# Rescheduling the parameter-row transposes and the coefficient setup of both layers around the first norm and the first projections

A Trainium2 kernel in raw Bass, reviewed for correctness before it was run.

## The reference

~~~python
import math
import jax, jax.numpy as jnp
from jax import lax
import numpy as np
D_MODEL = 1024
BATCH = 1
SEQ = 256
DEPTH = 2
CHUNK = 64
HEAD_DIM = 64
RWKV_HEADS = 8
SB_HEADS = 8
RWKV_W = RWKV_HEADS * HEAD_DIM
SB_W = SB_HEADS * HEAD_DIM
D_MIX = RWKV_W + SB_W
DECAY_RANK = 32
ICLR_RANK = 32
VRES_RANK = 32
GATE_RANK = 96
D_FF = 3584
N_EXPERTS = 8
TOP_K = 2
SB_BLOCK = 128
NORM_EPS = 1e-6
LNX_EPS = 64e-5
DECAY_SCALE = math.exp(-0.5)
kernel_name = 'hybrid_rwkv7_stickbreaking_moe_block'
def _rwkv_cols(has_vres):
    return 3 * RWKV_W + DECAY_RANK + ICLR_RANK + GATE_RANK + (VRES_RANK if has_vres else 0)
def _rmsnorm(x, g):
    xf = x.astype(jnp.float32)
    y = xf * lax.rsqrt(jnp.mean(xf * xf, axis=-1, keepdims=True) + NORM_EPS)
    return (y * g.astype(jnp.float32)).astype(x.dtype)
def _heads(t, n_heads):
    return t.reshape(t.shape[:-1] + (n_heads, t.shape[-1] // n_heads))
def _token_shift(p, mu):
    prev = jnp.pad(p, ((0, 0), (1, 0), (0, 0)))[:, :-1]
    return p + mu * (prev - p)
def _rwkv7_scan(r, w, k, v, z, b):
    def step(S, inp):
        r_t, w_t, k_t, v_t, z_t, b_t = inp
        Sz = jnp.einsum('bhvk,bhk->bhv', S, z_t)
        S = S * w_t[:, :, None, :] + Sz[..., None] * b_t[:, :, None, :] + v_t[..., None] * k_t[:, :, None, :]
        return S, jnp.einsum('bhvk,bhk->bhv', S, r_t)
    B, T, H, N = r.shape
    xs = (jnp.moveaxis(r, 1, 0), jnp.moveaxis(w, 1, 0), jnp.moveaxis(k, 1, 0),
          jnp.moveaxis(v, 1, 0), jnp.moveaxis(z, 1, 0), jnp.moveaxis(b, 1, 0))
    _, ys = lax.scan(step, jnp.zeros((B, H, N, N), jnp.float32), xs)
    return jnp.moveaxis(ys, 0, 1)
def _rwkv7_group(proj, p, v_first):
    f32 = jnp.float32
    has_vres = v_first is not None
    sizes = [RWKV_W] * 3 + [DECAY_RANK, ICLR_RANK, GATE_RANK] + ([VRES_RANK] if has_vres else [])
    parts = jnp.split(_token_shift(proj, p['mu']), [int(o) for o in np.cumsum(sizes)[:-1]], axis=-1)
    r, k, v, w_dn, a_dn, g_dn = parts[:6]
    decay = jnp.exp(-DECAY_SCALE * jax.nn.sigmoid((p['decay0'] + jnp.tanh(w_dn) @ p['decay_up']).astype(f32)))
    iclr = jax.nn.sigmoid((p['iclr0'] + a_dn @ p['iclr_up']).astype(f32))
    gate = (jax.nn.sigmoid(g_dn) @ p['gate_up']).astype(f32)
    if has_vres:
        v = v + (v_first - v) * jax.nn.sigmoid(p['vres0'] + parts[6] @ p['vres_up'])
    else:
        v_first = v
    r, k, v = r.astype(f32), k.astype(f32), v.astype(f32)
    kk = _heads(k * p['k_k'], RWKV_HEADS)
    kk = kk * lax.rsqrt(jnp.maximum(jnp.sum(kk * kk, axis=-1, keepdims=True), 1e-12))
    k = k * (1.0 + (iclr - 1.0) * p['k_a'])
    rh, kh, vh = _heads(r, RWKV_HEADS), _heads(k, RWKV_HEADS), _heads(v, RWKV_HEADS)
    wh, ah = _heads(decay, RWKV_HEADS), _heads(iclr, RWKV_HEADS)
    y = _rwkv7_scan(rh, wh, kh, vh, -kk, kk * ah)
    mean = jnp.mean(y, axis=-1, keepdims=True)
    var = jnp.mean(jnp.square(y - mean), axis=-1, keepdims=True)
    y = ((y - mean) * lax.rsqrt(var + LNX_EPS)).reshape(r.shape) * p['lnx_g'] + p['lnx_b']
    bonus = (jnp.sum(rh * kh * p['r_k'], axis=-1, keepdims=True) * vh).reshape(r.shape)
    return (y + bonus) * gate, v_first
def _stick_breaking(q, k, v):
    B, T, H, N = q.shape
    f32 = jnp.float32
    qh = jnp.transpose(q, (0, 2, 1, 3)).astype(f32) * (N ** -0.5)
    kh = jnp.transpose(k, (0, 2, 1, 3)).astype(f32)
    vh = jnp.transpose(v, (0, 2, 1, 3)).astype(f32)
    nb = T // SB_BLOCK
    q_blocks = jnp.transpose(qh.reshape(B, H, nb, SB_BLOCK, N), (2, 0, 1, 3, 4))
    kpos = jnp.arange(T)
    def block(args):
        qb, i = args
        qpos = i * SB_BLOCK + jnp.arange(SB_BLOCK)
        z = jnp.einsum('bhqd,bhkd->bhqk', qb, kh)
        mask = kpos[None, :] < qpos[:, None]
        log_keep = jnp.where(mask, jax.nn.log_sigmoid(-z), 0.0)
        between = lax.cumsum(log_keep, axis=3, reverse=True) - log_keep
        att = jnp.where(mask, jnp.exp(jax.nn.log_sigmoid(z) + between), 0.0)
        return jnp.einsum('bhqk,bhkd->bhqd', att, vh)
    o = lax.map(block, (q_blocks, jnp.arange(nb)))
    return jnp.transpose(o, (1, 0, 3, 2, 4)).reshape(B, T, H, N)
def _mixer(h, p, v_first):
    proj = h @ p['w_in']
    n_rwkv = p['mu'].shape[0]
    y_a, v_first = _rwkv7_group(proj[..., :n_rwkv], p, v_first)
    q, k, v = jnp.split(proj[..., n_rwkv:], 3, axis=-1)
    o = _stick_breaking(_heads(q, SB_HEADS), _heads(k, SB_HEADS), _heads(v, SB_HEADS))
    o = o * lax.rsqrt(jnp.mean(o * o, axis=-1, keepdims=True) + NORM_EPS)
    y_b = o.reshape(h.shape[:-1] + (SB_W,)) * p['sb_g']
    y = jnp.concatenate([y_a, y_b], axis=-1).astype(h.dtype) @ p['w_out']
    return y, v_first
def _swiglu(h, w_gate, w_up, w_down):
    return (jax.nn.silu(h @ w_gate) * (h @ w_up)) @ w_down
def _moe(h, router, w_gate, w_up, w_down):
    B, T, D = h.shape
    hf = h.reshape(B * T, D)
    logits = (hf @ router).astype(jnp.float32)
    top_v, top_i = lax.top_k(logits, TOP_K)
    gates = jax.nn.softmax(top_v, axis=-1)
    dense_gate = jnp.sum(jax.nn.one_hot(top_i, N_EXPERTS, dtype=jnp.float32) * gates[..., None], axis=1)
    dense_gate = dense_gate.astype(h.dtype)
    out = jnp.zeros_like(hf)
    for e in range(N_EXPERTS):
        out = out + dense_gate[:, e:e + 1] * _swiglu(hf, w_gate[e], w_up[e], w_down[e])
    return out.reshape(B, T, D)
def _gain(key, n):
    return 1.0 + 0.05 * jax.random.normal(key, (n,), jnp.float32)
def _normal(key, shape, scale):
    return scale * jax.random.normal(key, shape, jnp.float32)
def _init_layer(key, l):
    ks = jax.random.split(key, 24)
    has_vres = l > 0
    n_rwkv = _rwkv_cols(has_vres)
    s = '_' + str(l)
    p = {}
    p['mix_pre' + s] = _gain(ks[0], D_MODEL)
    p['w_in' + s] = _normal(ks[1], (D_MODEL, n_rwkv + 3 * SB_W), D_MODEL ** -0.5)
    p['mu' + s] = jax.random.uniform(ks[2], (n_rwkv,), jnp.float32)
    p['decay0' + s] = _normal(ks[3], (RWKV_W,), 1.0)
    p['decay_up' + s] = _normal(ks[4], (DECAY_RANK, RWKV_W), DECAY_RANK ** -0.5)
    p['iclr0' + s] = _normal(ks[5], (RWKV_W,), 0.5)
    p['iclr_up' + s] = _normal(ks[6], (ICLR_RANK, RWKV_W), ICLR_RANK ** -0.5)
    p['gate_up' + s] = _normal(ks[7], (GATE_RANK, RWKV_W), GATE_RANK ** -0.5)
    if has_vres:
        p['vres0' + s] = _normal(ks[8], (RWKV_W,), 0.5)
        p['vres_up' + s] = _normal(ks[9], (VRES_RANK, RWKV_W), VRES_RANK ** -0.5)
    p['k_k' + s] = 0.85 + _normal(ks[10], (RWKV_W,), 0.05)
    p['k_a' + s] = 1.0 + _normal(ks[11], (RWKV_W,), 0.05)
    p['r_k' + s] = _normal(ks[12], (RWKV_HEADS, HEAD_DIM), 0.1)
    p['lnx_g' + s] = _gain(ks[13], RWKV_W)
    p['lnx_b' + s] = _normal(ks[14], (RWKV_W,), 0.02)
    p['sb_g' + s] = _gain(ks[15], SB_W)
    p['w_out' + s] = _normal(ks[16], (D_MIX, D_MODEL), D_MIX ** -0.5)
    p['mix_post' + s] = _gain(ks[17], D_MODEL)
    p['ffn_pre' + s] = _gain(ks[18], D_MODEL)
    if l % 2 == 0:
        p['ff_gate' + s] = _normal(ks[19], (D_MODEL, D_FF), D_MODEL ** -0.5)
        p['ff_up' + s] = _normal(ks[20], (D_MODEL, D_FF), D_MODEL ** -0.5)
        p['ff_down' + s] = _normal(ks[21], (D_FF, D_MODEL), D_FF ** -0.5)
    else:
        p['router' + s] = _normal(ks[19], (D_MODEL, N_EXPERTS), D_MODEL ** -0.5)
        p['moe_gate' + s] = _normal(ks[20], (N_EXPERTS, D_MODEL, D_FF), D_MODEL ** -0.5)
        p['moe_up' + s] = _normal(ks[21], (N_EXPERTS, D_MODEL, D_FF), D_MODEL ** -0.5)
        p['moe_down' + s] = _normal(ks[22], (N_EXPERTS, D_FF, D_MODEL), D_FF ** -0.5)
    p['ffn_post' + s] = _gain(ks[23], D_MODEL)
    return p
def setup_inputs(seed: int = 0) -> dict:
    key = jax.random.key(seed)
    ks = jax.random.split(key, DEPTH + 1)
    params = {'x': jax.random.normal(ks[0], (BATCH, SEQ, D_MODEL), jnp.float32)}
    for l in range(DEPTH):
        params.update(_init_layer(ks[l + 1], l))
    return params
def reference(x,
              mix_pre_0, w_in_0, mu_0, decay0_0, decay_up_0, iclr0_0, iclr_up_0, gate_up_0,
              k_k_0, k_a_0, r_k_0, lnx_g_0, lnx_b_0, sb_g_0, w_out_0, mix_post_0,
              ffn_pre_0, ff_gate_0, ff_up_0, ff_down_0, ffn_post_0,
              mix_pre_1, w_in_1, mu_1, decay0_1, decay_up_1, iclr0_1, iclr_up_1, gate_up_1,
              vres0_1, vres_up_1,
              k_k_1, k_a_1, r_k_1, lnx_g_1, lnx_b_1, sb_g_1, w_out_1, mix_post_1,
              ffn_pre_1, router_1, moe_gate_1, moe_up_1, moe_down_1, ffn_post_1):
    layers = [
        dict(mix_pre=mix_pre_0, w_in=w_in_0, mu=mu_0, decay0=decay0_0, decay_up=decay_up_0,
             iclr0=iclr0_0, iclr_up=iclr_up_0, gate_up=gate_up_0, k_k=k_k_0, k_a=k_a_0,
             r_k=r_k_0, lnx_g=lnx_g_0, lnx_b=lnx_b_0, sb_g=sb_g_0, w_out=w_out_0,
             mix_post=mix_post_0, ffn_pre=ffn_pre_0, ffn=(ff_gate_0, ff_up_0, ff_down_0),
             ffn_post=ffn_post_0),
        dict(mix_pre=mix_pre_1, w_in=w_in_1, mu=mu_1, decay0=decay0_1, decay_up=decay_up_1,
             iclr0=iclr0_1, iclr_up=iclr_up_1, gate_up=gate_up_1, vres0=vres0_1, vres_up=vres_up_1,
             k_k=k_k_1, k_a=k_a_1, r_k=r_k_1, lnx_g=lnx_g_1, lnx_b=lnx_b_1, sb_g=sb_g_1,
             w_out=w_out_1, mix_post=mix_post_1, ffn_pre=ffn_pre_1,
             ffn=(router_1, moe_gate_1, moe_up_1, moe_down_1), ffn_post=ffn_post_1),
    ]
    v_first = None
    for l in range(DEPTH):
        p = layers[l]
        y, v_first = _mixer(_rmsnorm(x, p['mix_pre']), p, v_first)
        x = x + _rmsnorm(y, p['mix_post'])
        hn = _rmsnorm(x, p['ffn_pre'])
        f = _swiglu(hn, *p['ffn']) if l % 2 == 0 else _moe(hn, *p['ffn'])
        x = x + _rmsnorm(f, p['ffn_post'])
    return x
_drawn_inputs = setup_inputs
def setup_inputs(seed=0):
    import zlib
    import numpy as np
    out = dict(_drawn_inputs(seed))
    spreads = {}
    factors = {}
    for name, (base, spread) in spreads.items():
        noise = np.random.default_rng([zlib.crc32(name.encode()), seed]).standard_normal(out[name].shape)
        drawn = base * np.exp(spread * noise) if base else spread * noise
        out[name] = __import__('jax').numpy.asarray(drawn.astype(out[name].dtype))
    for name, factor in factors.items():
        out[name] = (out[name] * factor).astype(out[name].dtype)
    return out
~~~

## The kernel before

This version passed the check below.

Parts that the change does not touch are left out, as marked.

~~~python
import math
from contextlib import ExitStack
import numpy as np
import concourse.bass as bass
import concourse.mybir as mybir
F32, F32R, I32 = mybir.dt.float32, mybir.dt.float32r, mybir.dt.int32
ALU, ACT, AX = mybir.AluOpType, mybir.ActivationFunctionType, mybir.AxisListType
P = 128
TOK, D, F = 256, 1024, 3584
TT = TOK // P
KD = D // P
HD = 64
RW = 512
G = RW // P
NSB = 8
LO_WA, LO_G = 64, 96
RANK = 32
NE, BIG, SMALL, EXTRA = 8, 96, 64, 6
SEL = BIG + SMALL
COLS, SMALL_AT, LAST_AT = 24, 12, 24
MAX_PAIRS = NE // 2 + EXTRA
FB = 512
NB = F // FB
FT = 256
NF = F // FT
NC = TOK // HD
MID = HD // 2 - 1
LEVELS = 6
DECAY_SCALE = math.exp(-0.5)
NORM_EPS, LNX_EPS = 1e-6, 64e-5
MASKED = -1e30
EXP_LN_TABLE = 6
ROW = dict(mu=0, decay0=14, iclr0=18, vres0=22, k_k=26, k_a=30, r_k=34, lnx_g=38, lnx_b=42, sb_g=46,
           mix_pre=50, ffn_pre=58)
NROWS = 66
LAYER_INPUTS = ["mix_pre", "w_in", "mu", "decay0", "decay_up", "iclr0", "iclr_up", "gate_up", "k_k",
                "k_a", "r_k", "lnx_g", "lnx_b", "sb_g", "w_out", "mix_post", "ffn_pre"]
INPUTS = (["x"] + [n + "_0" for n in LAYER_INPUTS + ["ff_gate", "ff_up", "ff_down", "ffn_post"]]
          + [n + "_1" for n in LAYER_INPUTS + ["vres0", "vres_up", "router", "moe_gate", "moe_up",
                                               "moe_down", "ffn_post"]])
SIGNALS = """x_loaded params_loaded zeroed ident_ready consts cols_mm cols_ready coef_ready ups_zero ups_loaded
# ... lines 42 to 76 left out
def build(nc, a, out):
    with ExitStack() as ctx:
        s = {n: ctx.enter_context(nc.semaphore(n)) for n in SIGNALS}
        mw_loaded = [s["mw_loaded0"], s["mw_loaded1"]]
        bank = [ctx.enter_context(nc.psum_tensor(f"bank{i}", [P, 512], F32)) for i in range(8)]
# ... lines 82 to 110 left out
        gpost, = after(("gpost", [D], F32))
        ident, ones, neg_ones, heads1, heads64, iota1, eps = after(
            ("ident", [P], F32), ("ones", [P], F32), ("neg_ones", [P], F32), ("heads1", [P], F32),
            ("heads64", [P], F32), ("iota1", [P], F32), ("eps", [2], F32))
        cols0, cols1, coef0, coef1 = after(("cols0", [NROWS], F32), ("cols1", [NROWS], F32),
                                           ("coef0", [18], F32), ("coef1", [18], F32))
        carry, = after(("carry", [NC - 1, G, 2], F32))
# ... lines 118 to 175 left out
        assert top[0] <= nc.sbuf_usable_end, (top[0], nc.sbuf_usable_end)
        rows, cols, coef = [rows0, rows1], [cols0, cols1], [coef0, coef1]
        def L(name, l):
            return a[f"{name}_{l}"]
# ... lines 180 to 209 left out
        FIRST_BIG_BANKS = (3, 4)
        def first_big(j):
            return bank[FIRST_BIG_BANKS[j]][:, 0:4 * BIG].rearrange("p (k n) -> p k n", n=BIG)
        SCATTER_BANKS, LAST_BANKS, LAST_SEL_BANK = (2, 7, 3, 4), (2, 0, 3, 4), 1
# ... lines 214 to 228 left out
        NORM_BUSY, ROUTE_BUSY = (18, 21, 14, 3, 3), (19, 4)
# ... lines 230 to 235 left out
        def load_rows(eng, l):
            eng.wait_ge(s["zeroed"], l + 1)
            nl = width(l) - 3 * RW - LO_WA
            def row(name, count, ap):
                eng.dma_start(rows[l][ROW[name]:ROW[name] + count], ap).then_inc(s["params_loaded"], 16)
            row("mu", 12, L("mu", l)[0:3 * RW].rearrange("(r p) -> r p", p=P))
            eng.dma_start(rows[l][12:13, 0:LO_WA], L("mu", l)[3 * RW:3 * RW + LO_WA].unsqueeze(0)
                          ).then_inc(s["params_loaded"], 16)
            eng.dma_start(rows[l][13:14, 0:nl], L("mu", l)[3 * RW + LO_WA:width(l)].unsqueeze(0)
                          ).then_inc(s["params_loaded"], 16)
            for name in ("decay0", "iclr0", "k_k", "k_a", "lnx_g", "lnx_b", "sb_g") + ("vres0",) * l:
# ... lines 247 to 251 left out
        def _(sp):
# ... lines 253 to 332 left out
            def pair_loads(i, last, first):
# ... lines 334 to 351 left out
                for u in range(1, NB):
# ... lines 353 to 357 left out
                    load_columns("big_up_loaded", big_up, big[1], u)
                    if first and u == 1:
                        sp.wait_ge(s["table_ready"], 1)
                    if first or u > 1:
# ... lines 362 to 380 left out
        def _(pool):
# ... lines 382 to 389 left out
            for l in range(2):
                nc.gpsimd.memset(rows[l][:], 0.0).then_inc(s["zeroed"], 1)
            def zero_ups():
                for w in (up_dec, up_icl, up_gate, up_vres):
                    last = nc.gpsimd.memset(w[:], 0.0)
                last.then_inc(s["ups_zero"], 1)
            link(nc.gpsimd.memset(ident[:], 0.0))
            nc.gpsimd.affine_select(out=ident[:], in_=ident[:], compare_op=ALU.not_equal, fill=1.0,
                                    base=0, pattern=[[-1, P]], channel_multiplier=1
                                    ).then_inc(s["ident_ready"], 1)
# ... lines 400 to 468 left out
            pool.wait_ge(s["gate_done"], 2 * G)
            v1 = rkv[:, 8:12]
            link(nc.gpsimd.tensor_tensor(vdiff[:], vf[:], v1, ALU.subtract))
            link(nc.gpsimd.tensor_tensor(vdiff[:], vdiff[:], vr[:], ALU.mult))
            nc.gpsimd.tensor_tensor(v1, v1, vdiff[:], ALU.add).then_inc(s["v_ready"], 1)
            pool.wait_ge(s["v_ready"], 1)
            pool.dma_start(gpre[:], L("ffn_pre", 1).partition_broadcast(P)).then_inc(s["gpre_loaded"], 16)
            merges(1)
            load_post(3)
            pool.wait_ge(s["table_ready"], 1)
            nc.gpsimd.memset(acc[:], 0.0).then_inc(s["acc_added"], 4)
        @block.scalar
        def _(act):
            step = [0]
            def link(ins):
                step[0] += 1
                ins.then_inc(s["act_step"], 1)
                act.wait_ge(s["act_step"], step[0])
            def exp_ln_table():
                nc.scalar.add_instruction(mybir.InstLoadActFuncSet(
                    name=nc.get_next_instruction_name(), engine=mybir.EngineType.Activation,
                    act_func_set_id=EXP_LN_TABLE, ins=[], outs=[]))
            load_rows(act, 0)
            def columns(l):
                act.wait_ge(s["cols_mm"], l + 1)
                nc.scalar.copy(cols[l][:], bank[6 + l][:, 0:NROWS]).then_inc(s["cols_ready"], 1)
            exp_ln_table()
            columns(0)
            def root(done, t):
                link(nc.scalar.activation(rstd[:, t:t + 1], ms[:, t:t + 1], ACT.Ln))
                nc.scalar.activation(rstd[:, t:t + 1], rstd[:, t:t + 1], ACT.Exp, scale=-0.5
                                     ).then_inc(s[done], 1)
            def norm_tile(n, t):
                if n:
                    act.wait_ge(s["x_ready"], 2 * (n - 1) + t + 1)
                nc.scalar.activation(xn[:, t], x[:, t], ACT.Square, accum_out=ss[:, t:t + 1]
                                     ).then_inc(s["sq_done"], 1)
                act.wait_ge(s["ms_done"], 2 * n + t + 1)
                root("rstd_done", t)
            def norm(n):
                l, gain = n // 2, ROW["ffn_pre" if n % 2 else "mix_pre"]
                for k in range(KD):
                    if n != 1 and k // 2 % 2:
                        continue
                    act.wait_ge(s["xT_mm"], 4 * n + k // 2 + 1)
                    src = bank[k // 2][:, (k % 2) * TOK:(k % 2 + 1) * TOK]
                    dst = xT_hi[:, k] if n == 1 else xnT[:, k]
                    nc.scalar.activation(dst, src, ACT.Copy, scale=cols[l][:, gain + k:gain + k + 1]
                                         ).then_inc(s["xT_act"], 1)
            def mixer(l):
                def block_bank(b, m=P, n=TOK):
                    return bank[4 + b % 4][0:m, 0:n]
                def shift(b):
                    act.wait_ge(s["proj_mm"], 24 * l + b + 1)
                    m = P if b < 12 else low_m(l, b)
                    dst = rkv[:, b] if b < 8 else vtile(l, b - 8) if b < 12 else lw[0:m, b - 12]
                    nc.scalar.activation(dst, block_bank(b, m), ACT.Copy, scale=coef[l][0:m, b:b + 1]
                                         ).then_inc(s["shift_act"], 1)
                def copy(b):
                    act.wait_ge(s["proj_mm"], 24 * l + b + 1)
                    if b < 22:
                        nc.scalar.activation(sbqk[:, b - 14], block_bank(b), ACT.Copy,
                                             scale=HD ** -0.5 if b < 18 else 1.0
                                             ).then_inc(s["sb_copied"], 1)
                    else:
                        nc.scalar.copy(sbv[:, b - 22], block_bank(b, n=512)).then_inc(s["sb_copied"], 1)
                act.wait_ge(s["coef_ready"], 2)
                for b in range(14):
                    shift(b)
                act.wait_ge(s["shifted"], 14 * l + 13)
                nc.scalar.activation(lw[0:RANK, 0], lw[0:RANK, 0], ACT.Tanh).then_inc(s["lw_ready"], 1)
                act.wait_ge(s["shifted"], 14 * l + 14)
                nc.scalar.activation(lw[0:LO_G, 1], lw[0:LO_G, 1], ACT.Sigmoid).then_inc(s["lw_ready"], 1)
                copy(14)
                copy(15)
                for g in range(G):
                    act.wait_ge(s["upA_mm"], l * G + g + 1)
                    d0, i0 = ROW["decay0"] + g, ROW["iclr0"] + g
                    nc.scalar.activation(sig[:, g], bank[g][:, 0:TOK], ACT.Sigmoid,
                                         bias=cols[l][:, d0:d0 + 1])
                    nc.scalar.activation(icl[:, g], bank[g][:, TOK:2 * TOK], ACT.Sigmoid,
                                         bias=cols[l][:, i0:i0 + 1]).then_inc(s["dec_done"], 1)
                copy(16)
                copy(17)
                act.wait_ge(s["kkr_done"], l + 1)
                nc.scalar.activation(rn[:], kk[:], ACT.Square).then_inc(s["kksq_done"], 1)
                for g in range(G):
                    act.wait_ge(s["upB_mm"], l * G + g + 1)
                    if l:
                        v0 = ROW["vres0"] + g
                        nc.scalar.activation(vr[:, g], bank[g][:, TOK:2 * TOK], ACT.Sigmoid,
                                             bias=cols[l][:, v0:v0 + 1])
                    nc.scalar.copy(gate[:, g], bank[g][:, 0:TOK]).then_inc(s["gate_done"], 1)
                exp_ln_table()
                act.wait_ge(s["cd_done"], l + 1)
# ... lines 564 to 698 left out
                if not first:
                    act.wait_ge(q.dn_mm, tile * q.T - q.T)
                nc.scalar.copy(d_hi[:, slot], raw_d[:, slot]).then_inc(q.d_hi, 1)
            def silu_of(q, u, v):
                act.wait_ge(q.gu_mm, u + 1)
                nc.scalar.activation(silu[:, v], bank[v][:, 0:FT], ACT.Silu).then_inc(q.silu, 1)
            def hT_of(q, u, v):
                act.wait_ge(q.tr_mm, u + 1)
                nc.scalar.copy(hT_hi[:, v], bank[2 + v][:, 0:2 * P].rearrange("p (c n) -> p c n", n=P)
                               ).then_inc(q.hT_hi, 1)
            def tiles(q, f0, load0, u0, local, next_split=True):
                for w in range(2):
                    slot, nxt = (w + q.slot0) % 2, (w + 1 + q.slot0) % 2
                    if next_split or w == 0:
                        split_gu(q, nxt, f0 + w + 1, load0 + 1 + w, first=local + w == 0)
                    for t in range(q.T):
                        v = (w * q.T + t) % 2
                        u = u0 + w * q.T + t
                        silu_of(q, u, v)
                        if not (local == 0 and w == 0 and t == 0):
                            hT_of(q, u - 1, 1 - v)
                    split_d(q, slot, f0 + w, load0 + 1, first=local + w < 2)
            act.wait_ge(s["x_loaded"], 16)
            for t in range(TT):
                norm_tile(0, t)
            norm(0)
            columns(1)
            mixer(0)
            post_then_norm(0)
            split_gu(ff, ff.slot0, 0, 1, first=True, pieces=(1,))
            tiles(ff, 0, 0, 0, 0)
            with act.Fori(1, NF // 2 - 1) as j:
                tiles(ff, 2 * j, j, 4 * j, 2)
            tiles(ff, NF - 2, NF // 2 - 1, 2 * NF - 4, 2, next_split=False)
            hT_of(ff, 2 * NF - 1, 1)
            exp_ln_table()
            post_then_norm(1)
            mixer(1)
            post_then_norm(2)
            act.wait_ge(s["mixed"], 16)
            def split_gate(b):
                for piece in range(2):
                    act.wait_ge(s["big_gate_loaded" + "01"[piece]], b * 16 + 16)
                    k = slice(piece * KD // 2, (piece + 1) * KD // 2)
                    nc.scalar.copy(gate_hi[:, k], big_gate[:, k]).then_inc(s["big_gate_hi"], 1)
            def split_up(b):
                for piece in range(2):
                    act.wait_ge(s["big_up_loaded" + "01"[piece]], b * 16 + 16)
                    k = slice(piece * KD // 2, (piece + 1) * KD // 2)
                    nc.scalar.copy(up_hi[:, k], big_up[:, k]).then_inc(s["big_up_hi"], 1)
            def split_down(b):
                act.wait_ge(s["big_down_loaded"], b * 16 + 16)
# ... lines 751 to 825 left out
        def _(dve):
# ... lines 827 to 831 left out
            TTop, TSop, STT = nc.vector.tensor_tensor, nc.vector.tensor_scalar, nc.vector.scalar_tensor_tensor
            def coefficients(l):
                dve.wait_ge(s["cols_ready"], l + 1)
                c = ROW["k_a"]
                TSop(coef[l][:, 0:14], cols[l][:, 0:14], -1.0, 1.0, ALU.mult, ALU.add)
                TSop(coef[l][:, 14:18], cols[l][:, c:c + G], -1.0, 1.0, ALU.mult, ALU.add
                     ).then_inc(s["coef_ready"], 1)
            def norm_tile(n, t):
                dve.wait_ge(s["sq_done"], 2 * n + t + 1)
                TSop(ms[:, t:t + 1], ss[:, t:t + 1], 1.0 / D, NORM_EPS, ALU.mult, ALU.add
                     ).then_inc(s["ms_done"], 1)
                dve.wait_ge(s["rstd_done"], 2 * n + t + 1)
                TSop(xn[:, t], x[:, t], rstd[:, t:t + 1], None, ALU.mult).then_inc(s["xn_ready"], 1)
            def norm(n):
                l, gain = n // 2, ROW["ffn_pre" if n % 2 else "mix_pre"]
                for k in range(KD):
                    if n != 1 and k // 2 % 2 == 0:
                        continue
                    dve.wait_ge(s["xT_mm"], 4 * n + k // 2 + 1)
                    src = bank[k // 2][:, (k % 2) * TOK:(k % 2 + 1) * TOK]
                    col = cols[l][:, gain + k:gain + k + 1]
                    if n == 1:
                        dve.wait_ge(s["xT_act"], 4 + 2 * (k // 2) + 2)
                        STT(xT_lo[:, k], src, col, xT_hi[:, k].bitcast(F32), ALU.mult, ALU.subtract
                            ).then_inc(s["xT_dve"], 1)
                    else:
                        TSop(xnT[:, k], src, col, None, ALU.mult).then_inc(s["xT_dve"], 1)
            def mixer(l):
                col = lambda name, g: cols[l][:, ROW[name] + g:ROW[name] + g + 1]
                for b in range(14):
                    m = P if b < 12 else low_m(l, b)
                    dst = rkv[:, b] if b < 8 else vtile(l, b - 8) if b < 12 else lw[0:m, b - 12]
                    dve.wait_ge(s["shift_act"], 14 * l + b + 1)
                    STT(dst[:, 1:TOK], bank[4 + b % 4][0:m, 0:TOK - 1], cols[l][0:m, b:b + 1],
                        dst[:, 1:TOK], ALU.mult, ALU.add).then_inc(s["shifted"], 1)
                dve.wait_ge(s["shifted"], 14 * l + 14)
                for g in range(G):
                    last = TSop(kk[:, g], rkv[:, 4 + g], col("k_k", g), None, ALU.mult)
                last.then_inc(s["kkr_done"], 1)
                for g in range(G):
                    dve.wait_ge(s["dec_done"], l * G + g + 1)
                    last = nc.vector.tensor_tensor_scan(cum[:, g], restart[:], sig[:, g], 0.0, ALU.mult, ALU.add)
                link(last)
                by_chunk = lambda ap: ap.rearrange("p g (c n) -> p g c n", c=NC)
                link(nc.vector.tensor_copy(smid[:], by_chunk(cum[:])[:, :, :, MID]))
                link(TTop(by_chunk(cum[:]), by_chunk(cum[:]), smid[:].unsqueeze(3).to_broadcast([P, G, NC, HD]),
                          ALU.subtract))
                TTop(sig[:], cum[:], sig[:], ALU.subtract).then_inc(s["cd_done"], 1)
                for g in range(G):
                    link(TSop(vscr(g), icl[:, g], col("k_a", g), coef[l][:, 14 + g:15 + g], ALU.mult,
                              ALU.add))
                    last = TTop(rkv[:, 4 + g], rkv[:, 4 + g], vscr(g), ALU.mult)
                link(last)
                dve.wait_ge(s["kkn_mm"], l + 1)
                for i in range(2):
                    last = TSop(rn[:, 2 * i:2 * i + 2], bank[i][:].rearrange("p (g n) -> p g n", g=2),
                                1e-12, None, ALU.max)
                last.then_inc(s["nn_done"], 1)
                dve.wait_ge(s["rn_done"], l + 1)
                link(TTop(kk[:], kk[:], rn[:], ALU.mult))
                dve.wait_ge(s["decays_done"], l + 1)
# ... lines 893 to 1036 left out
            def split_d(q, slot, tile, load, first=False):
                dve.wait_ge(q.d_hi, tile + 1)
                TTop(d_lo[:, slot], raw_d[:, slot], d_hi[:, slot].bitcast(F32), ALU.subtract
                     ).then_inc(q.d_lo, 1)
            def h_of(q, u, v):
                dve.wait_ge(q.silu, u + 1)
                TTop(h[:, v], silu[:, v], bank[v][:, FT:2 * FT], ALU.mult).then_inc(q.h_done, 1)
            def hT_of(q, u, v):
                dve.wait_ge(q.hT_hi, u + 1)
                TTop(hT_lo[:, v], bank[2 + v][:, 0:2 * P].rearrange("p (c n) -> p c n", n=P),
                     hT_hi[:, v].bitcast(F32), ALU.subtract).then_inc(q.hT_lo, 1)
            def tiles(q, f0, load0, u0, local, next_split=True):
                for w in range(2):
                    slot, nxt = (w + q.slot0) % 2, (w + 1 + q.slot0) % 2
                    if next_split or w == 0:
                        split_gu(q, nxt, f0 + w + 1, None)
                    for t in range(q.T):
                        v = (w * q.T + t) % 2
                        u = u0 + w * q.T + t
                        h_of(q, u, v)
                        if not (local == 0 and w == 0 and t == 0):
                            hT_of(q, u - 1, 1 - v)
                    split_d(q, slot, f0 + w, None)
            for t in range(TT):
                norm_tile(0, t)
            norm(0)
            coefficients(0)
            dve.wait_ge(s["consts"], 1)
            for i, rows_ in enumerate(halves):
                nc.vector.tensor_copy(score_mask[rows_], up_mask[rows_, :, rows_])
                nc.vector.tensor_copy(first_mask[rows_, 0], wide_masks[rows_, LEVELS, rows_])
                nc.vector.tensor_copy(first_mask[rows_, 1], wide_masks[rows_, 0, rows_])
                nc.vector.tensor_copy(level_mask[rows_], wide_masks[rows_, 1:LEVELS, rows_])
                last = nc.vector.tensor_copy(ident2[rows_], ident[rows_, rows_])
            last.then_inc(s["masks_ready"], 1)
            dve.wait_ge(s["masks_ready"], 1)
            link(nc.vector.tensor_tensor_scan(iota1[:], ones[:], ones[:], 0.0, ALU.mult, ALU.add))
            coefficients(1)
            mixer(0)
            post_then_norm(0)
            split_gu(ff, ff.slot0, 0, None, pieces=(1,))
            tiles(ff, 0, 0, 0, 0)
            with dve.Fori(1, NF // 2 - 1) as j:
                tiles(ff, 2 * j, j, 4 * j, 2)
            tiles(ff, NF - 2, None, 2 * NF - 4, 2, next_split=False)
            hT_of(ff, 2 * NF - 1, 1)
            post_then_norm(1)
            mixer(1)
            post_then_norm(2)
            dve.wait_ge(s["gpre_loaded"], 16)
            dve.wait_ge(s["xT_mm"], 16)
            for t in range(TT):
                last = TTop(xn[:, t], xn[:, t], gpre[:], ALU.mult)
            last.then_inc(s["hn_ready"], 1)
            def split_gate(b):
                for piece in range(2):
                    dve.wait_ge(s["big_gate_hi"], b * 2 + piece + 1)
                    k = slice(piece * KD // 2, (piece + 1) * KD // 2)
                    TTop(gate_lo[:, k], big_gate[:, k], gate_hi[:, k].bitcast(F32), ALU.subtract
                         ).then_inc(s["big_gate_lo"], 1)
            def split_up(b):
                for piece in range(2):
                    dve.wait_ge(s["big_up_hi"], b * 2 + piece + 1)
# ... lines 1100 to 1110 left out
            R = lambda i: route[:, i].rearrange("p (t e) -> p t e", t=TT)
# ... lines 1112 to 1253 left out
                        big_hT(b)
                        split_down(b)
                    dve.wait_ge(s["small_silu"], b + 1)
                    TTop(h_small[:], h_small[:], bank[5][:, FB // 2:FB], ALU.mult).then_inc(s["small_h"], 1)
                if not last:
                    for j in range(3):
                        gathered(i + 1, j)
                    split_gate(i * NB + NB)
                    split_up(i * NB + NB)
                    for n, at in enumerate(SCATTER_BANKS):
                        dve.wait_ge(s["scatter_mm"], i * 4 + n + 1)
                        dve.wait_ge(s["acc_added"], i * 4 + n + 1)
                        TTop(acc_piece(n), acc_piece(n), bank[at][:], ALU.add).then_inc(s["acc_added"], 1)
            each_pair(dve, pair_step)
            post_mean(3, 0)
            post_scale(3, 0)
            post_mean(3, 1)
            post_add(3, 0)
            post_scale(3, 1)
            post_add(3, 1)
        @block.tensor
        def _(pe):
            mm = nc.tensor.matmul
            def columns(l):
                pe.wait_ge(s["params_loaded"], 16 * (13 + 14 * l))
                nc.tensor.transpose(bank[6 + l][:, 0:NROWS], rows[l][0:NROWS, :], ident[0:NROWS, 0:NROWS]
                                    ).then_inc(s["cols_mm"], 1)
            def norm(n):
                for t in range(TT):
                    if n == 2 and t == 0:
                        keep_busy(bank[2], NORM_BUSY[0])
                    elif n and t:
                        keep_busy(bank[5 if n == 2 else 7], NORM_BUSY[1])
                    pe.wait_ge(s["xn_ready"], 2 * n + t + 1)
                    for k in range(KD):
                        at_c = (k % 2) * TOK + t * P
                        last = nc.tensor.transpose(bank[k // 2][:, at_c:at_c + P],
                                                   xn[:, t, k * P:(k + 1) * P], ident[:])
                        if t and k % 2:
                            last.then_inc(s["xT_mm"], 1)
                if n:
                    keep_busy(bank[5 if n == 2 else 7], NORM_BUSY[1 + n])
            def mixer(l):
                W = lambda j: raw_gu[:, (9 * l + j) % 2]
                def loaded(j):
                    q = 9 * l + j
                    pe.wait_ge(mw_loaded[q % 2], 16 * (q // 2 + 1))
                def project(b, j, c0, m):
                    if b >= 4:
                        if b - 4 < 14:
                            pe.wait_ge(s["shifted"], 14 * l + b - 3)
                        else:
                            pe.wait_ge(s["sb_copied"], 10 * l + b - 17)
                    for k in range(KD):
                        last = mm(bank[4 + b % 4][0:m, 0:TOK], W(j)[:, k, c0:c0 + m], xnT[:, k],
                                  start=k == 0, stop=k == KD - 1)
                    last.then_inc(s["proj_mm"], 1)
                    return last
                pe.wait_ge(s["xT_act"], [4, 16][l])
                pe.wait_ge(s["xT_dve"], [4, 16][l])
                b = 0
                for j in range(3):
                    loaded(j)
                    for i in range(4):
                        project(b, j, i * P, P)
                        b += 1
                loaded(3)
                project(12, 3, 0, LO_WA)
                project(13, 3, LO_WA, low_m(l, 13))
                loaded(4)
                project(14, 4, 0, P)
                project(15, 4, P, P)
                pe.wait_ge(s["ups_loaded"], [48, 112][l])
                pe.wait_ge(s["lw_ready"], 2 * l + 1)
                for g in range(G):
                    ch = slice(g * P, (g + 1) * P)
                    mm(bank[g][:, 0:TOK], up_dec[0:LO_WA, ch], lw[0:LO_WA, 0], start=True, stop=True)
                    mm(bank[g][:, TOK:2 * TOK], up_icl[0:LO_WA, ch], lw[0:LO_WA, 0], start=True, stop=True
                       ).then_inc(s["upA_mm"], 1)
                project(16, 4, 2 * P, P)
                project(17, 4, 3 * P, P)
                pe.wait_ge(s["lw_ready"], 2 * l + 2)
                mg = low_m(l, 13)
                for g in range(G):
                    pe.wait_ge(s["dec_done"], l * G + g + 1)
                    ch = slice(g * P, (g + 1) * P)
                    last = mm(bank[g][:, 0:TOK], up_gate[0:mg, ch], lw[0:mg, 1], start=True, stop=True)
                    if l:
                        last = mm(bank[g][:, TOK:2 * TOK], up_vres[0:mg, ch], lw[0:mg, 1], start=True,
                                  stop=True)
                    last.then_inc(s["upB_mm"], 1)
                loaded(5)
# ... lines 1346 to 1363 left out
                for pair in range(2):
                    for g in range(G):
                        for i in range(2):
                            last = mm(bank[2 + pair][halves[1 - i], pair_of_heads(g)],
                                      vtile(l, g)[:, chunk(2 * pair + i)], ident[:], start=True, stop=True,
                                      skip_group_check=True)
                    last.then_inc(s["tok_mm"], 1)
# ... lines 1371 to 1423 left out
                def bk_transposes(c):
                    for g in range(G):
                        for i, src in ((c % 2, icl), (1 - c % 2, rkv[:, 4:8])):
                            last = mm(bank[(4, 5, 4)[c]][halves[i], pair_of_heads(g)], src[:, g, chunk(c)], ident[:],
                                      start=True, stop=True, skip_group_check=True)
                    last.then_inc(s["bk_mm"], 1)
# ... lines 1430 to 1475 left out
                def before_u(c):
                    if c < NC - 1:
                        mm(bank[1][:], ident[:], state[:, c % 2].rearrange("p g n -> p (g n)"), start=True, stop=False,
                           skip_group_check=True)
                    if c >= 2:
# ... lines 1481 to 1571 left out
                def project_out(t, half, k0, first):
                    for k in range(k0, k0 + G):
                        pe.wait_ge(s["mixed"], l * KD + (k - G if k >= G else k + G) + 1)
                        last = mm(post_src(2 * l, t, half), yo[:, k, t * P:(t + 1) * P],
                                  W(7 + half)[:, k], start=first and k == k0,
                                  stop=not first and k == k0 + G - 1)
                    return last
                loaded(7)
# ... lines 1580 to 1593 left out
            def gu_products(q, u, v, slot, wait_split, tile, wait_bank):
# ... lines 1595 to 1599 left out
                for k in range(KD):
                    if wait_split and k == KD // 2:
                        pe.wait_ge(q.gu_lo, 2 * tile + 2)
                    hi = xT_hi[:, k, t * P:(t + 1) * P]
# ... lines 1604 to 1608 left out
            def transposes(q, u, v):
                pe.wait_ge(q.h_done, u + 1)
                for c in range(2):
                    last = nc.tensor.transpose(bank[2 + v][:, c * P:(c + 1) * P], h[:, v, c * P:(c + 1) * P],
                                               ident[:])
                last.then_inc(q.tr_mm, 1)
            def down_products(q, u, v, slot, tile, wait_split, first, final):
# ... lines 1616 to 1619 left out
                for half in range(2):
                    cl = slice(half * 512, (half + 1) * 512)
                    for c in range(2):
                        o = bank[y0 + half][:]
                        st, fi = first and c == 0, final and c == 1
                        mm(o, hT_hi[:, v, c], d_hi[:, slot, c, cl], start=st, stop=False)
                        mm(o, hT_hi[:, v, c], d_lo[:, slot, c, cl], start=False, stop=False)
# ... lines 1627 to 1630 left out
                    slot = (w + q.slot0) % 2
                    for t in range(q.T):
                        i = w * q.T + t
                        v, u, ul = i % 2, u0 + i, local * q.T + i
                        gu_products(q, u, v, slot, t == 0, f0 + w, ul >= 2)
                        if ul >= 1:
                            if ul >= 3:
                                pe.wait_ge(q.hT_lo, u - 1)
                            transposes(q, u - 1, 1 - v)
                        if ul >= 2:
                            back = 2 // q.T
                            down_products(q, u - 2, v, (w - back + q.slot0) % 2, f0 + w - back, t == 0,
                                          ul - 2 < q.T, False)
            def tiles_end(q, u_end, f_end):
                pe.wait_ge(q.hT_lo, u_end - 1)
                transposes(q, u_end - 1, 1)
                slot_last = (NF - 1 + q.slot0) % 2
                slot_prev = slot_last if q.T == 2 else 1 - slot_last
                down_products(q, u_end - 2, 0, slot_prev, f_end - 2 // q.T, True, False, True if q.T == 2
                              else False)
                down_products(q, u_end - 1, 1, slot_last, f_end - 1, q.T == 1, False, True)
            def keep_busy(at, products):
                for _ in range(products):
                    mm(at[:, 0:P], ident[:], ident[:], start=True, stop=True, skip_group_check=True)
            pe.wait_ge(s["ident_ready"], 1)
            columns(0)
            norm(0)
            columns(1)
            pe.wait_ge(s["cols_ready"], 2)
            mixer(0)
            norm(1)
            pe.wait_ge(s["xT_dve"], 12)
            tiles(ff, 0, 0, 0, 0)
            with pe.Fori(1, NF // 2 - 1) as j:
                tiles(ff, 2 * j, j, 4 * j, 2)
            tiles(ff, NF - 2, None, 2 * NF - 4, 2)
            tiles_end(ff, 2 * NF, NF)
            norm(2)
            mixer(1)
            norm(3)
            pe.wait_ge(s["xT_act"], 20)
            pe.wait_ge(s["xT_dve"], 20)
            pe.wait_ge(s["router_loaded"], 16)
            for t in range(TT):
                for k in range(KD):
                    last = mm(bank[6][:, t * NE:(t + 1) * NE], xnT[:, k, t * P:(t + 1) * P], router[:, k],
                              start=k == 0, stop=k == KD - 1)
            last.then_inc(s["router_mm"], 1)
            keep_busy(bank[5], ROUTE_BUSY[0])
            pe.wait_ge(s["picks_done"], 1)
            picked = route[:, 6].rearrange("p (t e) -> p t e", t=TT)
            mm(bank[7][:, 0:NE], up_mask[:, 1], picked[:, 0], start=True, stop=True).then_inc(s["small_gate_mm"], 1)
            mm(bank[7][:, NE:2 * NE], ones[:], picked[:, 0], start=True, stop=False).then_inc(s["small_up_mm"], 1)
            mm(bank[7][:, NE:2 * NE], up_mask[:, 1], picked[:, 1], start=False, stop=True
# ... lines 1685 to 1713 left out
            def big_transposes(b):
                pe.wait_ge(s["big_h"], b + 1)
                for c in range(4):
                    last = nc.tensor.transpose(bank[2][:, c * BIG:(c + 1) * BIG], h_big[0:BIG, bass.ds(c, P, step=4)],
                                               ident[0:BIG, 0:BIG])
                last.then_inc(s["big_tr_mm"], 1)
            def small_transposes(b):
                pe.wait_ge(s["small_h"], b + 1)
                for c in range(2):
                    last = nc.tensor.transpose(bank[7][:, c * P:(c + 1) * P], h_small[:, bass.ds(c, P, step=2)],
                                               ident[:])
                last.then_inc(s["small_tr_mm"], 1)
            def big_rows(b, first, final):
                pe.wait_ge(s["big_hT_lo"], b + 1)
                for c in range(4):
                    if c % 2 == 0:
                        pe.wait_ge(s["big_down_lo"], b * 2 + c // 2 + 1)
                    for half in range(2):
                        cl = slice(half * 512, (half + 1) * 512)
                        o = bank[3 + half][0:BIG]
                        mm(o, hT_big_hi[:, c], down_hi[:, c, cl], start=first and c == 0, stop=False)
                        mm(o, hT_big_hi[:, c], down_lo[:, c, cl], start=False, stop=False)
                        last = mm(o, hT_big_lo[:, c], down_hi[:, c, cl], start=False, stop=final and c == 3)
                last.then_inc(s["big_down_mm"], 1)
            def small_rows(b, first, final):
                pe.wait_ge(s["small_hT"], b + 1)
                pe.wait_ge(s["small_down_loaded"], b * 16 + 16)
                for c in range(4):
                    for half in range(2):
                        last = mm(bank[6][half * HD:(half + 1) * HD], hT_small[:, c % 2, c // 2],
                                  small_down[:, c, half * 512:(half + 1) * 512], start=first and c == 0,
                                  stop=final and c == 3, skip_group_check=True)
                last.then_inc(s["small_down_mm"], 1)
            keep_busy(bank[5], ROUTE_BUSY[1])
# ... lines 1748 to 1763 left out
            def selections(i, at):
                pe.wait_ge(s["selg_done"], i + 1)
                for t in range(TT):
                    nc.tensor.transpose(bank[at][0:BIG, t * P:(t + 1) * P], selg_big[:, t], ident[:])
                    tr = nc.tensor.transpose(bank[at][:, TOK + t * P:TOK + (t + 1) * P],
                                             selg_small[:, t].rearrange("p z n -> p (z n)"), ident[:])
                tr.then_inc(s["sel_t_mm"], 1)
            def pair_step(i, last, first):
# ... lines 1772 to 1774 left out
                for u in range(NB):
# ... lines 1776 to 1789 left out
                    if u == NB - 1:
                        big_transposes(b)
                        big_rows(b, False, True)
                        if last:
# ... lines 1794 to 1796 left out
                            for n, at in enumerate(LAST_BANKS):
                                mm(bank[at][:], ident[:], acc_piece(n), start=True, stop=False)
                                mm(bank[at][:], selT_big[0:BIG, n // 2], y_big[0:BIG, n % 2 * 512:(n % 2 + 1) * 512],
                                   start=False, stop=False)
# ... lines 1801 to 1826 left out
def kernel(**inputs):
# ... lines 1828 to 1831 left out
    for name in INPUTS:
        array = np.ascontiguousarray(inputs[name])
        arrays["in_" + name] = array
        aps[name] = nc.dram_tensor("in_" + name, array.shape, mybir.dt.from_np(array.dtype),
                                   kind="ExternalInput").ap()
    out = nc.dram_tensor("out_0", (1, TOK, D), F32, kind="ExternalOutput").ap()
# ... lines 1838 to 1841 left out
~~~

## The change

The start of the kernel waited for all parameter rows of both layers to be transposed into `cols` before any projection could begin. The change moves layer 0's transpose between the two token tiles of the first norm, and layer 1's transpose to after the eighth projection, so that the row loads hide behind the work on `x`. Layer 0's transpose keeps bank 6 and layer 1's now uses bank 0, which is free after the first norm. The single wait for both transposes is replaced by finer waits: DVE waits before its share of the norm, PE before it reuses bank 6, and ACT for one set of coefficients per layer.

~~~diff
--- before.py
+++ after.py
@@ -490,11 +490,10 @@
                     act_func_set_id=EXP_LN_TABLE, ins=[], outs=[]))
             load_rows(act, 0)
             def columns(l):
                 act.wait_ge(s["cols_mm"], l + 1)
-                nc.scalar.copy(cols[l][:], bank[6 + l][:, 0:NROWS]).then_inc(s["cols_ready"], 1)
+                nc.scalar.copy(cols[l][:], bank[6 * (1 - l)][:, 0:NROWS]).then_inc(s["cols_ready"], 1)
             exp_ln_table()
-            columns(0)
             def root(done, t):
                 link(nc.scalar.activation(rstd[:, t:t + 1], ms[:, t:t + 1], ACT.Ln))
                 nc.scalar.activation(rstd[:, t:t + 1], rstd[:, t:t + 1], ACT.Exp, scale=-0.5
                                      ).then_inc(s[done], 1)
@@ -531,11 +530,13 @@
                                              scale=HD ** -0.5 if b < 18 else 1.0
                                              ).then_inc(s["sb_copied"], 1)
                     else:
                         nc.scalar.copy(sbv[:, b - 22], block_bank(b, n=512)).then_inc(s["sb_copied"], 1)
-                act.wait_ge(s["coef_ready"], 2)
+                act.wait_ge(s["coef_ready"], l + 1)
                 for b in range(14):
                     shift(b)
+                    if l == 0 and b == 7:
+                        columns(1)
                 act.wait_ge(s["shifted"], 14 * l + 13)
                 nc.scalar.activation(lw[0:RANK, 0], lw[0:RANK, 0], ACT.Tanh).then_inc(s["lw_ready"], 1)
                 act.wait_ge(s["shifted"], 14 * l + 14)
                 nc.scalar.activation(lw[0:LO_G, 1], lw[0:LO_G, 1], ACT.Sigmoid).then_inc(s["lw_ready"], 1)
@@ -720,10 +721,10 @@
                     split_d(q, slot, f0 + w, load0 + 1, first=local + w < 2)
             act.wait_ge(s["x_loaded"], 16)
             for t in range(TT):
                 norm_tile(0, t)
+            columns(0)
             norm(0)
-            columns(1)
             mixer(0)
             post_then_norm(0)
             split_gu(ff, ff.slot0, 0, 1, first=True, pieces=(1,))
             tiles(ff, 0, 0, 0, 0)
@@ -863,8 +864,10 @@
                     dst = rkv[:, b] if b < 8 else vtile(l, b - 8) if b < 12 else lw[0:m, b - 12]
                     dve.wait_ge(s["shift_act"], 14 * l + b + 1)
                     STT(dst[:, 1:TOK], bank[4 + b % 4][0:m, 0:TOK - 1], cols[l][0:m, b:b + 1],
                         dst[:, 1:TOK], ALU.mult, ALU.add).then_inc(s["shifted"], 1)
+                    if l == 0 and b == 7:
+                        coefficients(1)
                 dve.wait_ge(s["shifted"], 14 * l + 14)
                 for g in range(G):
                     last = TSop(kk[:, g], rkv[:, 4 + g], col("k_k", g), None, ALU.mult)
                 last.then_inc(s["kkr_done"], 1)
@@ -1058,8 +1061,9 @@
                             hT_of(q, u - 1, 1 - v)
                     split_d(q, slot, f0 + w, None)
             for t in range(TT):
                 norm_tile(0, t)
+            dve.wait_ge(s["cols_ready"], 1)
             norm(0)
             coefficients(0)
             dve.wait_ge(s["consts"], 1)
             for i, rows_ in enumerate(halves):
@@ -1070,9 +1074,8 @@
                 last = nc.vector.tensor_copy(ident2[rows_], ident[rows_, rows_])
             last.then_inc(s["masks_ready"], 1)
             dve.wait_ge(s["masks_ready"], 1)
             link(nc.vector.tensor_tensor_scan(iota1[:], ones[:], ones[:], 0.0, ALU.mult, ALU.add))
-            coefficients(1)
             mixer(0)
             post_then_norm(0)
             split_gu(ff, ff.slot0, 0, None, pieces=(1,))
             tiles(ff, 0, 0, 0, 0)
@@ -1275,12 +1278,14 @@
         def _(pe):
             mm = nc.tensor.matmul
             def columns(l):
                 pe.wait_ge(s["params_loaded"], 16 * (13 + 14 * l))
-                nc.tensor.transpose(bank[6 + l][:, 0:NROWS], rows[l][0:NROWS, :], ident[0:NROWS, 0:NROWS]
+                nc.tensor.transpose(bank[6 * (1 - l)][:, 0:NROWS], rows[l][0:NROWS, :], ident[0:NROWS, 0:NROWS]
                                     ).then_inc(s["cols_mm"], 1)
             def norm(n):
                 for t in range(TT):
+                    if n == 0 and t:
+                        columns(0)
                     if n == 2 and t == 0:
                         keep_busy(bank[2], NORM_BUSY[0])
                     elif n and t:
                         keep_busy(bank[5 if n == 2 else 7], NORM_BUSY[1])
@@ -1298,8 +1303,10 @@
                 def loaded(j):
                     q = 9 * l + j
                     pe.wait_ge(mw_loaded[q % 2], 16 * (q // 2 + 1))
                 def project(b, j, c0, m):
+                    if l == 0 and b == 2:
+                        pe.wait_ge(s["cols_ready"], 1)
                     if b >= 4:
                         if b - 4 < 14:
                             pe.wait_ge(s["shifted"], 14 * l + b - 3)
                         else:
@@ -1316,8 +1323,10 @@
                     loaded(j)
                     for i in range(4):
                         project(b, j, i * P, P)
                         b += 1
+                    if l == 0 and j == 1:
+                        columns(1)
                 loaded(3)
                 project(12, 3, 0, LO_WA)
                 project(13, 3, LO_WA, low_m(l, 13))
                 loaded(4)
@@ -1652,12 +1661,9 @@
             def keep_busy(at, products):
                 for _ in range(products):
                     mm(at[:, 0:P], ident[:], ident[:], start=True, stop=True, skip_group_check=True)
             pe.wait_ge(s["ident_ready"], 1)
-            columns(0)
             norm(0)
-            columns(1)
-            pe.wait_ge(s["cols_ready"], 2)
             mixer(0)
             norm(1)
             pe.wait_ge(s["xT_dve"], 12)
             tiles(ff, 0, 0, 0, 0)
~~~

## The check

The check is the build for the chip, then a run in the instruction-level simulator with its race detector on. The run must end, and the outputs must be finite and agree with the reference within bounds. The ways it can end:

A. it passes
B. a data race: two accesses to the same memory (SBUF, PSUM or DRAM) that nothing orders, a PSUM bank conflict among them
C. a semaphore race: a wait that different increments can meet, or an increment or clear that is not ordered with a wait and can change what the wait sees
D. deadlock or hang: instructions wait on each other for ever, whether the build finds the cycle, the simulator stops, or the run times out
E. NaN or inf turns up in an output or on the way
F. wrong values: finite, but they differ from the reference by more than the check allows
G. a read of memory that was never written or still holds another tile's data, or an access out of bounds
H. the build refuses the kernel: no space, an operand or instruction that the hardware rules do not allow, or a check of the builder such as low-precision accumulation
I. the chip stops the program with an error

## The review, before the run

**1. `cols[0]` inside ACT (least trusted).**
- The new ACT order is `norm_tile(0, 0)`, `norm_tile(0, 1)`, `columns(0)`, `norm(0)`.
- `columns(0)` waits for `cols_mm` >= 1, then writes `cols[0]` with `nc.scalar.copy(...)` and increments `cols_ready`.
- The next ACT instruction is the k = 0 activation of `norm(0)`, which reads `scale=cols[l][:, gain + k:gain + k + 1]`, column 50 of that tile.
- The only wait between them is `act.wait_ge(s["xT_mm"], 4 * n + k // 2 + 1)`, that is `xT_mm` >= 1.

Does `xT_mm` >= 1 imply that the copy finished? PE raises it in the t = 1 transposes. Those follow PE's own `columns(0)` transpose and a wait for `xn_ready` >= 2. `xn_ready` 2 comes from DVE after `rstd_done` 2, which ACT raised before its copy. PE first waits on `cols_ready` in `project` at b == 2, later than all of this. So no chain leads from the copy's completion to the activations for k = 0, 1, 4 and 5.

In the old order, `columns(0)` preceded both norm tiles. The `link` in `root` and the waits on `ms_done` then put a completed later ACT instruction between the write and the read. DVE was covered the same way through `sq_done`. The change restores DVE's ordering with `dve.wait_ge(s["cols_ready"], 1)`, but ACT gets no matching wait.

Program order on one engine is not treated as sufficient in this kernel. `root` links `Ln` to `Exp` on ACT, DVE waits on its own `shifted`, and Pool links its memset to `affine_select`. The Trainium skill's VectorE page reports stale same-engine reads without a semaphore, including a ScalarE accumulator output used as the next op's `scale`. By timing the copy probably ends first, since DVE still has a 1024-wide multiply to do. Values would then be right, but a detector working on ordering should report the pair.

**2. Bank 6.** PE transposes `rows0` into it, ACT copies it out, and project 2 overwrites it. `if l == 0 and b == 2: pe.wait_ge(s["cols_ready"], 1)` orders the overwrite. Safe.

**3. Bank 0.**
- It held xT for k = 0 and 1, read by ACT. PE waits for `xT_act` >= 4 and `xT_dve` >= 4 before the mixer, so `columns(1)` may overwrite it.
- The next writer is upA at g = 0, behind `lw_ready` >= 1. ACT raises that at `Tanh`, after its copy of bank 0. Safe.

**4. Semaphore counts.**
- `cols_mm` and `cols_ready` each rise twice, from one engine each. Waits for 1 and 2 are unambiguous.
- `coef_ready` is now waited for at l + 1, and DVE raises it in that order. Safe.
- `params_loaded` thresholds of 208 and 432 are unchanged.

**5. Deadlock.**
- Project 7 needs `shifted` 4, which needs only shifts 0 to 3.
- PE then issues `columns(1)`. ACT reaches its copy after shift 7, and DVE reaches `coefficients(1)` after its own b = 7.
- Project 8 needs `shifted` 5, already reachable. There is no cycle in the visible code.
- Row loads on the hidden queues are a small risk, because `columns(1)` now follows the loads of W(0) and W(1).

**6. Other readers of `cols` and `coef`.**
- In the layer 0 mixer, ACT waits for `coef_ready` 1. DVE raises it after its own `cols_ready` wait, so later `cols[0]` bias reads are ordered.
- DVE reads `coef[0]` columns 14 to 17 after its self-wait on `shifted` 14.
- Apart from `coefficients(1)`, which reads `cols[1]` behind `cols_ready` >= 2, `cols[1]` and `coef[1]` are read only in later phases, behind many waits.

**7. Lifetime of `rows1`.** PE now reads it during the mixer. If its space is shared with a mixer tile, that could be another unordered access. Its allocation is not visible.

**8. Shapes and numerics.** The same transposes and copies run with the same extents; bank 0 is overwritten later with `start=True`. No change in values.

Chances: A 0.25, B 0.64, C 0.02, D 0.04, E 0.01, F 0.02, G 0.01, H 0.01, I 0.00.

Forecast: B.

## The result

The version failed with a data race.

~~~text
RaceCondition: Single-core race (core 0)
READ(cols0_71) without proper synchronization with prior op WRITE(cols0_71) which is Activation instruction #20, but this READ is only synchronized with Activation instructions through #19.
Prior Instruction I-1327 : ACT TensorCopy wait:S[cols_mm]>=1 out=[dt.float32@cols0_71_set:[[66, 128], [1, 66]]] in=[dt.float32@bank6_set:[[512, 128], [1, 66]]]  update:S[cols_ready]++1
Current Instruction I-1329 : ACT Activation wait:S[xT_mm]>=1 out=[dt.float32@xnT_51_set:[[2048, 128], [1, 256]]] in=[dt.float32@bank0_set:[[512, 128], [1, 256]], 0, dt.float32@cols0_71_set+50:[[66, 128], [1, 1]], 0] func=ActivationFunctionType.Copy  update:S[xT_act]++1
~~~

## The repair

A later version passed the same check. Against the failing version:

~~~diff
--- before.py
+++ after.py
@@ -717,18 +717,19 @@
                         u = u0 + w * q.T + t
                         silu_of(q, u, v)
                         if not (local == 0 and w == 0 and t == 0):
                             hT_of(q, u - 1, 1 - v)
                     split_d(q, slot, f0 + w, load0 + 1, first=local + w < 2)
             act.wait_ge(s["x_loaded"], 16)
             for t in range(TT):
                 norm_tile(0, t)
             columns(0)
+            act.wait_ge(s["cols_ready"], 1)
             norm(0)
             mixer(0)
             post_then_norm(0)
             split_gu(ff, ff.slot0, 0, 1, first=True, pieces=(1,))
             tiles(ff, 0, 0, 0, 0)
             with act.Fori(1, NF // 2 - 1) as j:
                 tiles(ff, 2 * j, j, 4 * j, 2)
             tiles(ff, NF - 2, NF // 2 - 1, 2 * NF - 4, 2, next_split=False)
             hT_of(ff, 2 * NF - 1, 1)
~~~

## Why

**The fault.** The change removes `columns(0)` from the start of the ACT program and puts it directly before `norm(0)`:

- `columns(0)` ends in `nc.scalar.copy(cols[l][:], bank[6 * (1 - l)][:, 0:NROWS]).then_inc(s["cols_ready"], 1)`, which writes `cols[0]`.
- The first activation of `norm(0)` uses `scale=cols[l][:, gain + k:gain + k + 1]`. With `mix_pre=50` and k = 0 that is column 50, the `cols0_71_set+50` of the message.
- The one wait between them is `act.wait_ge(s["xT_mm"], 4 * n + k // 2 + 1)`, which is `xT_mm` >= 1 for n = 0 and k = 0. The message prints the same wait on I-1329.

**Why that wait does not cover the copy.**

- PE raises `xT_mm` from the t = 1 transposes, after `pe.wait_ge(s["xn_ready"], 2 * n + t + 1)`, that is `xn_ready` >= 2.
- DVE raises `xn_ready` the second time after `rstd_done` >= 2.
- ACT raises `rstd_done` the second time from the `Exp` of `root` in `norm_tile(0, 1)`, which stands just before `columns(0)` in ACT's order.
- PE's own `columns(0)` is on the path, but it produces the copy's input and does not wait for the copy. PE first waits on `cols_ready` in `project` at b == 2.

So the chain reaches back to the `Exp` and no further. This agrees with "only synchronized with Activation instructions through #19" while the copy is #20, though the message does not name #19.

**Why the version before passed.** There the copy preceded both norm tiles. The later `Square` raises `sq_done`, DVE answers with `ms_done`, and ACT waits for that. This put a completed later ACT instruction between the write and the read. The move lost this indirect cover. The change gave DVE an explicit replacement, `dve.wait_ge(s["cols_ready"], 1)`, but within the norm that orders only DVE's half (k = 2, 3, 6, 7). ACT's half (k = 0, 1, 4, 5) got none.

**The repair.** One line is new: `act.wait_ge(s["cols_ready"], 1)` between `columns(0)` and `norm(0)`. The copy itself raises `cols_ready`, and the second increment comes only from `columns(1)` in the layer 0 mixer, so the value 1 can mean only this copy. The wait precedes all four ACT reads in `norm(0)`. It cannot block for ever on the copy: the copy waits for `cols_mm` from PE's `columns(0)`, which stands in PE's order before anything that needs ACT's `norm(0)`.

This cures the fault: the read now starts after the write has completed. The other printed lines of that hunk are context. The bank 0 placement, the wait in `project`, `coef_ready` at `l + 1` and the move of `columns(1)` stay as they were, and the repaired version passes with them.

**Not settled.** The message names one pair, with the read for k = 0; that the reads for k = 1, 4 and 5 are unordered too follows from the code alone. No run shows whether a wrong value was ever read.

## On a chip

It could do harm: ACT would scale a part of `xnT` with whatever `cols[0]` held before the copy landed. The Trainium skill's VectorE page reports stale same-engine reads without a semaphore, among them a ScalarE accumulator output used as the next op's `scale`; a plain copy in that role is not reported there. Here the wait on `xT_mm` gives the copy some time by chance, and how much was not run.

## The review in hindsight

The review forecast B and named the exact pair. The deciding step was to ask "Does `xT_mm` >= 1 imply that the copy finished?" and to follow the semaphore back from PE to DVE to the `rstd_done` that "ACT raised before its copy". Comparing the old order and noting that DVE got a replacement wait and ACT "no matching wait" closed it.

One side remark is too comfortable: "By timing the copy probably ends first, since DVE still has a 1024-wide multiply to do." This assumes the parameter rows arrive early. `columns(0)` on PE waits for `params_loaded`, and nothing on the way to `xn_ready` 2 depends on those rows. If they come late, DVE's multiply may already be done, and only PE's first two t = 1 transposes separate the `cols` transpose from `xT_mm` 1. The copy and the read would then lie close together. This did not affect the forecast.

## What to carry to other kernels

When a write is moved later in one engine's stream, list the readers on that same engine as well as on the others, and for each follow its wait back to the last instruction of the writing engine that the wait proves complete. A write that needed no wait before may have been covered by a round trip through another engine that used to come after it. Program order on one engine was not enough for the detector here; a wait on the semaphore that the write itself raises was.
